# A change to a kernel

A Trainium2 kernel in raw Bass. Each change is traced through the code before it is run; then its result is given, and at the end why.

## The inputs

From the reference program:

~~~python
D_MODEL = 2048
BATCH = 1
SEQ = 256
DEPTH = 1
MLA_HEADS = 8
QK_NOPE = 128
QK_ROPE = 64
V_HEAD = 128
Q_LORA = 512
KV_LORA = 512
ROPE_THETA = 10000.0
SWA_Q_HEADS = 16
SWA_KV_HEADS = 2
SWA_GROUP = SWA_Q_HEADS // SWA_KV_HEADS
SWA_HEAD_DIM = 64
WINDOW = 128
BLOCK = 128
REL_BUCKETS = 32
REL_MAX_DIST = 128
MLP_HIDDEN = 4 * D_MODEL
EPS = 1e-6
MLA_WIDTH = MLA_HEADS * V_HEAD
SWA_WIDTH = SWA_Q_HEADS * SWA_HEAD_DIM
MIX_WIDTH = MLA_WIDTH + SWA_WIDTH
SWA_KV_WIDTH = SWA_KV_HEADS * SWA_HEAD_DIM
IN_WIDTH = Q_LORA + KV_LORA + QK_ROPE + SWA_WIDTH + 2 * SWA_KV_WIDTH
IN_SPLIT_POINTS = (
    Q_LORA,
    Q_LORA + KV_LORA,
    Q_LORA + KV_LORA + QK_ROPE,
    Q_LORA + KV_LORA + QK_ROPE + SWA_WIDTH,
    Q_LORA + KV_LORA + QK_ROPE + SWA_WIDTH + SWA_KV_WIDTH,
)
SGU_WIDTH = D_MODEL // 2
SGU_CHUNK = 128
SGU_GROUPS = 8
SGU_GROUP_DIM = SGU_WIDTH // SGU_GROUPS
HY_WIDTH = D_MODEL // 2
HY_ORDER = 2
HY_SHORT = 3
HY_EMB = 33
HY_BANDS = (HY_EMB - 1) // 2
def setup_inputs(seed=0):
    out = dict(first_inputs(seed))
    for name, value in second_inputs(seed + 1).items():
        if name != "x":
            out[name + "_2"] = value
    return out
def setup_inputs(seed=0):
    import zlib
    import numpy as np
    out = dict(_drawn_inputs(seed))
    spreads = {}
    factors = {'attn_norm': 3.325,
     'q_a_norm': 8.0,
     'kv_a_norm': 6.016,
     'sinks': 8.0,
     'b_ada_2': 8.0,
     'b_in_2': 8.0,
     'sgu_ln_g_2': 192.368,
     'sgu_ln_b_2': 200.0,
     'sgu_b_2': 200.0,
     'hy_conv_w_2': 2.876,
     'hy_conv_b_2': 8.0,
     'hy_w1_2': 7.767,
     'hy_b1_2': 8.0,
     'hy_w2_2': 6.526,
     'hy_b2_2': 8.0,
     'hy_freq_2': 8.0,
     'hy_w3_2': 5.813,
     'hy_skip_2': 2.994,
     'w_branch_b_2': 2.927,
     'b_o_2': 200.0,
     'ln1_b_2': 2.831,
     'b_m1_2': 8.0,
     'b_m2_2': 8.0,
     'ln2_b_2': 2.749,
     'sgu_w_2': 3.071}
    for name, (base, spread) in spreads.items():
        noise = np.random.default_rng([zlib.crc32(name.encode()), seed]).standard_normal(out[name].shape)
        drawn = base * np.exp(spread * noise) if base else spread * noise
        out[name] = __import__('jax').numpy.asarray(drawn.astype(out[name].dtype))
    for name, factor in factors.items():
        out[name] = (out[name] * factor).astype(out[name].dtype)
    return out
~~~

## The kernel

This version passes the check below. Parts that the changes do not touch are left out, as marked.

~~~python
import math
from contextlib import ExitStack
import concourse.bass as bass
import numpy as np
from concourse import mybir
F32 = mybir.dt.float32
F32R = mybir.dt.float32r
I32 = mybir.dt.int32
BF16 = mybir.dt.bfloat16
ALU = mybir.AluOpType
ACT = mybir.ActivationFunctionType
AX = mybir.AxisListType
P = 128
D = 2048
S = 256
NB = S // P
DC = D // P
Q_LORA = 512
KV_LORA = 512
LC = Q_LORA // P
NH = 8
ROPE = 64
HALF = ROPE // 2
SWH = 16
SWD = 64
NPAIR = SWH // 2
# ... lines 27 to 30 left out
HYC = 24
ALPHA = 2.0 ** 0.25
MLA_SCALE = 192.0 ** -0.5
SWA_SCALE = 64.0 ** -0.5
MASKED = -1e30
TILE = 2048
RING = 4
T_IN, T_QB, T_KVB, T_WOUT = 0, 20, 23, 27
# ... lines 39 to 44 stand in the diff
QT, QU = 32, 16
N_ADA = 96
ADA_Q = 12
def stream_order():
    order, a = [("w", w) for w in range(T_MLP1 + 2)], 0
    for step in range(T_MLP1, T_BA):
        order.append(("w", step + 2))
# ... lines 52 to 56 left out
WHERE = {what: n for n, what in enumerate(ORDER)}
QS = QT + ADA_Q
def place(w):
    return WHERE["w", w]
def first_unit(w):
    for t0, t1, u0, steps in (
        (T_IN, T_QB, U_IN, 16), (T_QB, T_WOUT, U_QB, 4), (T_WOUT, T_BA, U_WOUT, 16),
# ... lines 64 to 69 stand in the diff
                return u0 + w - t0, 1, True, 8
            return u0 + 2 * (w - t0), 2, True, 4
COLS = {}
NCOL = 0
for _name, _n in (
    ("attn_norm", 16), ("q_a_norm", 4), ("kv_a_norm", 4), ("mlp_norm", 16), ("final_norm", 16),
    ("b_ada", 96), ("b_in", 72), ("sgu_g", 8), ("sgu_b", 8), ("conv_w", 72), ("conv_b", 24),
# ... lines 77 to 89 left out
def _program(nc, dram, out, ctx):
    names = {}
    def sem(name):
        if name not in names:
            names[name] = ctx.enter_context(nc.semaphore(name))
        return names[name]
# ... lines 96 to 103 left out
    xs = at("xs", [P, DC, 2 * S], F32R, 64 * K)
    resid = at("resid", [P, DC, S], F32, 96 * K)
    H = 112 * K
    hs = at("hs", [P, DC, 2 * S], F32R, H)
    Z = 144 * K
# ... lines 109 to 111 left out
    ident = at("ident", [P, P], F32, o)
# ... lines 113 to 115 left out
    mask = at("mask", [P, 3 * P], F32, o + 1504)
# ... lines 117 to 126 left out
    v_tok = at("v_tok", [P, NB, NH * P], F32, H + 24 * K)
    bias = at("bias", [P, SWH, 3 * P], F32, Z)
    q_nope = at("q_nope", [P, NH, S], F32, Z)
    k_nope = at("k_nope", [P, NH, S], F32, Z + 8 * K)
    v_feat = at("v_feat", [P, NH, S], F32, Z + 16 * K)
    q_swa = at("q_swa", [P, NPAIR, S], F32, Z + 24 * K)
# ... lines 133 to 135 left out
    v_swa = at("v_swa", [P, S], F32, Z + 33 * K)
# ... lines 137 to 143 left out
    vs_tok = at("vs_tok", [P, NB, P], F32, Z + 41 * K)
    prob = at("prob", [P, 2, 3 * P], F32, Z + 42 * K)
    prob_t = at("prob_t", [P, 6, P], F32, Z + 45 * K)
    st = at("st", [P, 32], F32, Z + 48 * K)
# ... lines 148 to 198 left out
    ps = ctx.enter_context(nc.psum_tensor("ps", [P, 8, 512], F32))
    def col(name, i=0, n=1, parts=P):
        return cols[0:parts, bass.ds(i + COLS[name], n)]
    def f(ap):
        return ap.bitcast(F32)
# ... lines 204 to 208 left out
    evac_done = sem("evac_done")
# ... lines 210 to 215 left out
    def _(sp):
# ... lines 217 to 245 left out
        sp.wait_ge(sem("out_stored"), 16 * DC)
    @blk.gpsimd
    def _(pool):
# ... lines 249 to 252 left out
        pool.dma_start(ident[:], dram["ident"]).then_inc(sem("consts_loaded"), 16)
        pool.dma_start(mask[:], dram["window"]).then_inc(sem("consts_loaded"), 16)
        pool.memset(ones[:], 1.0).then_inc(sem("ones_ready"), 1)
        pool.memset(mod[:], 0.0).then_inc(sem("mod_cleared"), 1)
        pool.wait_ge(sem("bias_taken"), 6)
        pool.dma_start(mask[:], dram["causal"]).then_inc(sem("causal_loaded"), 16)
        pool.wait_ge(sem("attn_out"), NPAIR + NH // 2)
# ... lines 260 to 281 left out
    def _(pe):
        def gemm_tile(w, u, rhs, k0, j0, nj, first, last, wpar, upar, off=0, free=None):
# ... lines 284 to 289 left out
            for j in range(nj):
                for c in range(2):
                    a = off + (j * 2 + c) * P
                    o2 = ps[:, 2 * upar + c, :]
                    k = k0 + j
                    def high(stop):
                        return pe.matmul(o2, w_hi[:, wpar, a:a + P], rhs[:, k, :], start=(first and j == 0),
                                         stop=stop)
                    def low():
                        return pe.matmul(o2[:, S:2 * S], w_lo[:, wpar, a:a + P], rhs[:, k, 0:S], start=False,
                                         stop=False)
                    if last and j == nj - 1:
                        low()
                        mm = high(True)
                    else:
                        high(False)
                        mm = low()
            return mm
# ... lines 308 to 314 stand in the diff
                k0 = 0 if starts else 8
                mm = gemm_tile(w, uu + i, rhs, k0, 0, nj, starts, ends, w % 2, (u + i) % 2,
                               off=i * 1024)
            mm.then_inc(tile_done, 1)
        def stats(src, n, first, last, bank=4):
            for i in range(n):
                mm = pe.matmul(ps[:, bank, 0:S], ones[:], src[:, i, :], start=(first and i == 0),
                               stop=(last and i == n - 1))
# ... lines 323 to 327 left out
        def swa_scores(b):
            for h in range(2):
                a = slice(64 * h, 64 * h + 64)
                for c0, qb, kb in ((0, 0, 0), (P, 1, 0), (2 * P, 1, 1)):
                    mm = pe.matmul(ps[:, 4 + h, c0:c0 + P], q_swa[a, b, qb * P:qb * P + P],
                                   k_swa[a, kb * P:kb * P + P], start=True, stop=True)
            return mm
        def mla_scores(b):
            for h in range(2):
                hd = 2 * b + h
                s, r = divmod(hd, 4)
                a = slice(32 * r, 32 * r + 32)
                for c0, qb, n in ((0, 0, P), (P, 1, S)):
                    o2 = ps[:, 4 + h, c0:c0 + n]
                    qc = slice(qb * P, qb * P + P)
                    pe.matmul(o2, q_nope[:, hd, qc], k_nope[:, hd, 0:n], start=True, stop=False)
                    pe.matmul(o2, q_rope[a, 2 * s, qc], k_rope[a, 0, 0:n], start=False, stop=False)
                    mm = pe.matmul(o2, q_rope[a, 2 * s + 1, qc], k_rope[a, 1, 0:n], start=False, stop=True)
            return mm
        def turn_probs():
            for h in range(2):
                for j in range(3):
                    i = 3 * h + j
# ... lines 351 to 360 stand in the diff
            return mm
        def mla_values(b):
# ... lines 363 to 378 stand in the diff
                else:
                    pe.wait_ge(sem("bias_taken"), ch)
                for g in range(4):
                    a = slice(32 * g, 32 * g + 32)
                    for k in range(16):
                        o2 = ps[:, 4 + g, k * SWH:(k + 1) * SWH]
# ... lines 385 to 410 stand in the diff
                pe.wait_ge(sem("scores_taken"), NPAIR)
            stats(sq[:, i], 4, True, True, bank=4 + i).then_inc(sem("c_summed"), 1)
        for w in range(T_QB, T_WOUT):
            if w == T_QB:
                pe.wait_ge(sem("cq_split"), 1)
# ... lines 416 to 450 stand in the diff
        pe.wait_ge(sem("xs_ready"), 2 * (DC // 4))
        def mlp(t0, u0):
            with pe.Fori(0, 4) as q:
                for l in range(QT):
                    if l == QT // 2:
                        pe.wait_ge(evac_done, QU * q + u0 + 4)
                    if l == QT // 2 + 1:
                        pe.wait_ge(evac_done, QU * q + u0 + QU // 2)
                    tile(t0 + l, xs if l < QT // 2 else hs, l, q)
        mlp(T_MLP1, U_MLP1)
# ... lines 461 to 463 left out
        pe.wait_ge(sem("xs_ready"), 3 * (DC // 4))
        for w in range(T_Z, T_BA):
            tile(w, xs)
            if w == T_Z + 9:
                pe.wait_ge(evac_done, U_Z + 4)
# ... lines 469 to 500 left out
        for i in range(4):
# ... lines 502 to 514 left out
            for m in range(4):
                src = m // 2
                o2 = ps[:, m, :]
# ... lines 518 to 530 left out
            for m in range(4):
                o2 = ps[:, 4 + m, :]
# ... lines 533 to 571 left out
        pe.wait_ge(sem("xs_ready"), 4 * (DC // 4))
# ... lines 573 to 575 left out
    def _(act):
        done = [0]
        def link(ins):
            ins.then_inc(sem("act_step"), 1)
            done[0] += 1
            act.wait_ge(sem("act_step"), done[0])
        def split(w, q=None, places=0):
            n = place(w)
            land = 16 * (n // RING + 1)
            act.wait_ge(loaded[n % RING], land if q is None else 16 * (places // RING) * q + land)
            if q is not None:
                act.wait_ge(tile_done, QT * q + w - 1)
            elif w >= 2:
                act.wait_ge(tile_done, w - 1)
            act.activation(w_hi[:, w % 2, :], stage[:, n % RING, :], ACT.Copy).then_inc(hi_ready, 1)
        def take_cross(u, w, q=None):
            act.wait_ge(tile_done, w + 1 if q is None else QT * q + w + 1)
            if q is not None or u >= 2:
                act.wait_ge(evac_done, u - 1 if q is None else QU * q + u - 1)
            b = 2 * (u % 2)
            act.activation(tev[:, u % 2], ps[:, b:b + 2, S:2 * S], ACT.Copy).then_inc(cross_ready, 1)
# ... lines 597 to 609 left out
        for g in range(4):
            for i in range(4 * g, 4 * g + 4):
                act.activation(xs[:, i, 0:S], resid[:, i, :], ACT.Copy, scale=col("attn_norm", i)).then_inc(
# ... lines 613 to 620 left out
        def softmax_exp(b):
            act.wait_ge(sem("max_ready"), b + 1)
            for h in range(2):
                for j, a in ((0, slice(0, P)), (1, slice(P, 3 * P))):
                    i = 2 * h + j
                    act.activation(prob[:, h, a], prob[:, h, a], ACT.Exp, bias=st[:, 10 + i:11 + i],
                                   accum_out=st[:, 14 + i:15 + i]).then_inc(sem("exp_done"), 1)
        def take_turned(b):
            act.wait_ge(sem("probs_turned"), b + 1)
            if b:
                act.wait_ge(sem("values_ready"), b)
            act.activation(prob_t[:, 0:4], ps[:, 6, :].rearrange("p (a b) -> p a b", b=P), ACT.Copy).then_inc(
                sem("probs_t_ready"), 1)
            act.activation(prob_t[:, 4:6], ps[:, 7, 0:2 * P].rearrange("p (a b) -> p a b", b=P), ACT.Copy).then_inc(
                sem("probs_t_ready"), 1)
        def latent(i):
            act.wait_ge(evac_done, U_IN + 8 + 2 * i)
            act.activation(sq[:, i], c_raw[:, 4 * i:4 * i + 4, :], ACT.Square).then_inc(sem("c_squared"), 1)
# ... lines 639 to 666 stand in the diff
            split(w + 2)
# ... lines 668 to 684 stand in the diff
                take_cross(u, w)
            if w == T_WOUT + 4:
                act.wait_ge(sem("c_loaded"), 16)
                act.activation(cond[:], c_row[:], ACT.Exp, scale=-1.0).then_inc(sem("cond_exp"), 1)
        squares("m_squared", "m_summed", lambda g: act.wait_ge(evac_done, U_MLP1 - 8 + 2 * (g + 1)))
        root()
        for g in range(4):
            act.wait_ge(sem("m_scaled"), g + 1)
            for i in range(4):
                act.activation(xs[:, 4 * g + i, 0:S], nrm[:, g % 2, i, :], ACT.Copy,
                               scale=col("mlp_norm", 4 * g + i)).then_inc(sem("xs_hi"), 1)
        def mlp_quarter(q, t0, u0, ups, places):
            for l in range(QT):
                if not isinstance(q, int) or t0 + l + 2 + QT * q < N_TILES:
                    split(t0 + l + 2, q, places)
                if l % 2:
                    j = l // 2
                    take_cross(u0 + j, t0 + l, q)
                    if j < QU // 2:
                        act.wait_ge(squared, QU // 2 * q + ups + j + 1)
                        act.activation(hs[:, 2 * j:2 * j + 2, 0:S], tev[:, j % 2], ACT.Copy).then_inc(act_hi, 1)
        with act.Fori(0, 4) as q:
            mlp_quarter(q, T_MLP1, U_MLP1, 0, QS)
        squares("f_squared", "f_summed", lambda g: act.wait_ge(evac_done, U_Z))
        root()
        for g in range(4):
            act.wait_ge(sem("nrm_ready"), g + 1)
            act.activation(xs[:, 4 * g:4 * g + 4, 0:S], nrm[:, g % 2], ACT.Copy).then_inc(sem("nrm_hi"), 1)
        for w in range(T_Z, T_BA):
            split(w + 2)
            u, nu, ends, _ = first_unit(w)
            i = u - U_Z
            if ends:
                take_cross(u, w)
                if i < 24:
                    act.wait_ge(sem("z_ready"), i + 1)
                    if i < 4:
                        dst, fn = z_v[:, 2 * i:2 * i + 2, :], ACT.Gelu
                    elif i < 8:
                        dst, fn = z_u[:, 2 * i - 8:2 * i - 6, :], ACT.Gelu
                    elif i < 16:
                        dst, fn = mixacc[:, 2 * i - 16:2 * i - 14, :], ACT.Sigmoid
                    else:
                        dst, fn = gate_b[:, 2 * i - 32:2 * i - 30, :], ACT.Sigmoid
                    act.activation(dst, tev[:, u % 2], fn).then_inc(evac_done, 1)
# ... lines 730 to 735 left out
            if w in (T_Z + 14, T_Z + 16):
                j = (w - T_Z - 14) // 2
                act.wait_ge(sem("vn_turned"), j + 1)
                act.activation(vn_tok[:, j].rearrange("p (a b) -> p a b", a=2), ps[:, 6:8, :], ACT.Copy).then_inc(
                    sem("vn_taken"), 1)
            if w == T_Z + 19:
                act.wait_ge(sem("gated"), 1)
                act.activation(y_a[:, :, 0:S], z_v[:], ACT.Copy).then_inc(sem("ya_hi"), 1)
# ... lines 744 to 753 left out
        act.activation(f_hi[:], f_raw[:], ACT.Copy).then_inc(sem("dft_hi"), 1)
        act.activation(g_hl[:, :, 0:S], g_raw[:], ACT.Copy).then_inc(sem("dft_hi"), 1)
        act.activation(f_nyq[:], n_raw[:], ACT.Copy).then_inc(sem("dft_hi"), 1)
        act.wait_ge(sem("delta_loaded"), 16)
        for i in range(4):
            half, n = divmod(i, 2)
            if n == 0:
                if half:
                    act.wait_ge(sem("filters_split"), 2)
                for j in range(NB):
                    act.activation(win[:, j, :], delta[:, half * 512:half * 512 + 512], ACT.Exp,
                                   scale=col("negt", j)).then_inc(sem("win_ready"), 1)
# ... lines 766 to 823 left out
    def _(dve):
        done = [0]
        def link(ins):
            ins.then_inc(sem("vec_step"), 1)
            done[0] += 1
            dve.wait_ge(sem("vec_step"), done[0])
        tt, ts, stt = dve.tensor_tensor, dve.tensor_scalar, dve.scalar_tensor_tensor
        def split(w, q=None):
            n = place(w)
            dve.wait_ge(hi_ready, w + 1 if q is None else QT * q + w + 1)
            tt(w_lo[:, w % 2, :], stage[:, n % RING, :], f(w_hi[:, w % 2, :]), ALU.subtract).then_inc(lo_ready, 1)
# ... lines 835 to 848 left out
        def gather(u, q=None, bias=None):
            uu = u if q is None else QU * q + u
            dve.wait_ge(cross_ready, uu + 1)
            if q is not None or u >= 2:
                dve.wait_ge(evac_done, uu - 1)
            t = tev[:, u % 2]
            if bias is None:
                tt(t, banks(u, 0), t, ALU.add).then_inc(psum_free, 1)
            else:
                for c in range(2):
                    ins = stt(t[:, c, :], banks(u, 0)[:, c, :], bias(c), t[:, c, :], ALU.add, ALU.add)
                ins.then_inc(psum_free, 1)
# ... lines 861 to 866 left out
        for i in range(DC):
# ... lines 868 to 870 left out
            ins = stt(xs[:, i, S:2 * S], resid[:, i, :], col("attn_norm", i), f(xs[:, i, 0:S]), ALU.mult,
                      ALU.subtract)
            if i % 4 == 3:
                ins.then_inc(sem("xs_ready"), 1)
# ... lines 875 to 884 left out
        tt(rel_part[:, 2], rel[:, 0], rel_part[:, 1], ALU.subtract).then_inc(sem("rel_split"), 1)
        def turn_back(dst, src, n, shift, signal):
            link(ts(n, src, 1.0 / (2 * math.pi), shift, ALU.mult, ALU.add))
            link(ts(n, n, magic, -magic, ALU.add, ALU.add))
            link(stt(dst, n, -two_pi_1, src, ALU.mult, ALU.add))
            link(stt(dst, n, -two_pi_2, dst, ALU.mult, ALU.add))
            link(stt(dst, n, -two_pi_3, dst, ALU.mult, ALU.add))
            link(ts(dst, dst, 2 * math.pi * shift, 3.1415925, ALU.add, ALU.min))
            ts(dst, dst, -3.1415925, None, ALU.max).then_inc(signal, 1)
        link(ts(ang[:], pos_f[:], col("inv"), None, ALU.mult))
# ... lines 895 to 926 stand in the diff
                dst = (c_q, c_kv)[i]
                ins = stt(dst[:, c, S:2 * S], c_raw[:, 4 * i + c, :], col(("q_a_norm", "kv_a_norm")[i], c),
# ... lines 929 to 935 stand in the diff
                i = u - U_IN
                if i == 0:
                    tt(k_swa[:], t[:, 0, :], r_x[:], ALU.mult)
                    tt(v_swa[:], t[:, 1, :], r_x[:], ALU.mult).then_inc(evac_done, 1)
                else:
                    if i < 5:
                        dst = q_swa[:, 2 * i - 2:2 * i, :]
                    elif i == 5:
                        dst = k_rope[:]
# ... lines 945 to 952 stand in the diff
                a = (kb * 2 + half) * 16
                pk = posk_f[:, a:a + 16].unsqueeze(2).broadcast_to([P, 16, P])
# ... lines 955 to 976 stand in the diff
            link_all = [tt(rope_tmp[:, 0, :], x1, cos[:], ALU.mult), tt(rope_tmp[:, 1, :], x2, sin[:], ALU.mult),
                        tt(rope_tmp[:, 2, :], x2, cos[:], ALU.mult)]
            link(tt(rope_tmp[:, 3, :], x1, sin[:], ALU.mult))
            tt(x1, rope_tmp[:, 0, :], rope_tmp[:, 1, :], ALU.subtract)
            link(tt(x2, rope_tmp[:, 2, :], rope_tmp[:, 3, :], ALU.add))
            if signal is not None:
                dve.nop().then_inc(signal, 1)
        rope(k_rope[:, 0, :], k_rope[:, 1, :], sem("rope_done"))
# ... lines 985 to 987 left out
        dve.nop().then_inc(sem("c_taken"), 2)
        for w in range(T_QB, T_WOUT):
            split(w + 2)
            u0, nu, ends, _ = first_unit(w)
            for u in range(u0, u0 + nu):
                t = gather(u)
                i = u - U_QB
                if i < 4:
                    dst = q_nope[:, 2 * i:2 * i + 2, :]
# ... lines 997 to 1017 stand in the diff
                t = gather(u)
                c = 2 * (u - U_WOUT)
                tt(resid[:, c:c + 2, :], t, resid[:, c:c + 2, :], ALU.add).then_inc(evac_done, 1)
            if w == T_WOUT + 6:
                dve.wait_ge(sem("cond_exp"), 1)
                link(ts(cond[:], cond[:], 1.0, None, ALU.add))
            if w == T_WOUT + 8:
                link(dve.reciprocal(cond[:], cond[:]))
            if w == T_WOUT + 10:
                dve.wait_ge(sem("mod_cleared"), 1)
                link(tt(cond[:], cond[:], c_row[:], ALU.mult))
        dve.wait_ge(evac_done, U_MLP1)
        dve.wait_ge(sem("m_summed"), 4)
        rsqrt(4, D, EPS, vb[:], 4)
        for g in range(5):
# ... lines 1033 to 1036 left out
            if g:
                for i in range(4 * g - 4, 4 * g):
                    dve.wait_ge(sem("xs_hi"), DC + i + 1)
                    ins = stt(xs[:, i, S:2 * S], nrm[:, (g - 1) % 2, i % 4, :], col("mlp_norm", i),
                              f(xs[:, i, 0:S]), ALU.mult, ALU.subtract)
                ins.then_inc(sem("xs_ready"), 1)
        def condition(w, q=None):
            n = place(w) + 1
            kind, a = ORDER[n]
            if kind == "a":
# ... lines 1047 to 1049 left out
                dst = mod[:, a:a + 1] if q is None else mod[:, bass.ds(ADA_Q * q + a, 1)]
                stt(src, src, 1.0, cond[:], ALU.mult, ALU.mult, accum_out=dst).then_inc(ada_mac, 1)
        def mlp_quarter(q, t0, u0, ups, second):
            for l in range(QT):
# ... lines 1054 to 1057 left out
                if l % 2:
                    j = l // 2
                    u = u0 + j
                    if j < QU // 2:
                        bias = (lambda c: col("b_m1", 16 * q + 2 * j + c)) if second else None
# ... lines 1063 to 1065 left out
                        tt(hs[:, 2 * j:2 * j + 2, S:2 * S], t, f(hs[:, 2 * j:2 * j + 2, 0:S]),
                           ALU.subtract).then_inc(evac_done, 1)
                    else:
                        t = gather(u, q)
                        c = 2 * j - QU
                        if second:
                            for i in range(2):
                                ins = stt(resid[:, c + i, :], t[:, i, :], mod[:, 80 + c + i:81 + c + i],
                                          resid[:, c + i, :], ALU.mult, ALU.add)
                        else:
                            ins = tt(resid[:, c:c + 2, :], t, resid[:, c:c + 2, :], ALU.add)
                        ins.then_inc(evac_done, 1)
# ... lines 1078 to 1082 left out
        dve.wait_ge(evac_done, U_Z)
# ... lines 1084 to 1089 left out
        def modulate(g, sh, sc):
            if g >= 2:
                dve.wait_ge(sem("xs_ready"), (8 if sh == 0 else 12) + g - 1)
            for i in range(4 * g, 4 * g + 4):
                ins = ts(nrm[:, g % 2, i % 4, :], resid[:, i, :], mod[:, sc + i:sc + i + 1],
# ... lines 1095 to 1167 left out
        for i in range(4):
# ... lines 1169 to 1190 left out
            for c in range(4):
                k = 4 * half + c
                ins = stt(z_h[:, k, :], z_h[:, k, :], col("skip", 8 * n + k), conv_t[:, c, :], ALU.mult, ALU.add)
# ... lines 1194 to 1203 left out
        for w in range(T_BB, T_WO):
# ... lines 1205 to 1209 left out
            tt(t, t, mixacc[:, c:c + 2, :], ALU.add).then_inc(sem("mix_ready"), 1)
            dve.wait_ge(sem("mix_hi"), u - U_BB + 1)
            tt(xs[:, c:c + 2, S:2 * S], t, f(xs[:, c:c + 2, 0:S]), ALU.subtract).then_inc(evac_done, 1)
        for w in range(T_WO, T_MLP2):
            split(w + 2)
            u, nu, ends, _ = first_unit(w)
            if ends:
                c = 2 * (u - U_WO)
                t = gather(u, None, lambda i: col("b_o", c + i))
                for i in range(2):
                    ins = stt(resid[:, c + i, :], t[:, i, :], mod[:, 32 + c + i:33 + c + i], resid[:, c + i, :],
                              ALU.mult, ALU.add)
                ins.then_inc(evac_done, 1)
        def layer_norm(name, g_, b_, k, each):
            dve.wait_ge(sem(name + "_meaned"), 1)
            link(ts(va[:], ps[:, 4, 0:S], 1.0 / D, None, ALU.mult))
            for g in range(4):
                tt(resid[:, 4 * g:4 * g + 4, :], resid[:, 4 * g:4 * g + 4, :], over(va, 4),
                   ALU.subtract).then_inc(sem(name + "_centered"), 1)
            dve.wait_ge(sem(name + "_summed"), 4)
            rsqrt(5, D, LN_EPS, vb[:], k)
            for g in range(4):
                link(tt(resid[:, 4 * g:4 * g + 4, :], resid[:, 4 * g:4 * g + 4, :], over(vb, 4), ALU.mult))
                for i in range(4 * g, 4 * g + 4):
                    ins = ts(resid[:, i, :], resid[:, i, :], col(g_, i), col(b_, i), ALU.mult, ALU.add)
                    if name == "ln2":
                        ins.then_inc(sem("out_ready"), 1)
# ... lines 1237 to 1241 left out
        dve.wait_ge(evac_done, U_MLP2)
        layer_norm("ln1", "ln1_g", "ln1_b", 7, None)
        modulated_lo(3, 4)
        for i in range(DC):
            ins = ts(resid[:, i, :], resid[:, i, :], ALPHA, g2b[:, i:i + 1], ALU.mult, ALU.add)
# ... lines 1247 to 1250 left out
        dve.wait_ge(evac_done, U_MLP2 + 4 * QU)
        layer_norm("ln2", "ln2_g", "ln2_b", 8, None)
def tiles_of(w, n_units, rows):
    steps = rows // P
    t = w.reshape(steps, P, n_units, 2 * P)
    if steps == 16:
        t = t.reshape(2, 8, P, n_units, 2 * P).transpose(3, 0, 2, 1, 4)
    elif steps == 8:
        t = t.transpose(2, 1, 0, 3)
    else:
        t = t.reshape(4, P, n_units // 2, 2, 2 * P).transpose(2, 1, 3, 0, 4)
    return t.reshape(-1, P, TILE)
def columns(v):
    return v.reshape(-1, P).T
def lay_out(a):
    f32 = np.float32
    w = a["w_in"][0]
    cq, ckv, kr, q_s, k_s, v_s = np.split(w, np.cumsum([Q_LORA, KV_LORA, ROPE, SWH * SWD, P]), axis=1)
    pair = np.arange(SWH).reshape(2, NPAIR).T.reshape(-1)
    q_s = q_s.reshape(D, SWH, SWD)[:, pair].reshape(D, -1)
    kr = np.concatenate([np.tile(kr[:, :HALF], (1, 4)), np.tile(kr[:, HALF:], (1, 4))], axis=1)
    w_in = np.concatenate([k_s, v_s, q_s, kr, cq, ckv], axis=1)
# ... lines 1273 to 1288 stand in the diff
                             *mlp(a["w_m1_2"], a["w_m2_2"])])
    ada = np.ascontiguousarray(a["w_ada_2"][0].T).reshape(N_ADA, P, TILE)
    stream = np.empty((N_TILES + N_ADA, P, TILE), f32)
    at = np.array([place(i) for i in range(N_TILES)])
    stream[at[:len(first)]] = first
    stream[at[len(first):]] = second
    stream[[WHERE["a", i] for i in range(N_ADA)]] = ada
    pos = a["positions"].reshape(S)
    key = (np.arange(4)[None, :, None] * 64 + np.arange(4)[:, None, None] * 16 + np.arange(16)).reshape(4, 64)
    rel = a["rel_bias"][:, pair]
    rel = np.stack([rel, np.concatenate([np.zeros((1, SWH), f32), rel[:-1]])], axis=1)
# ... lines 1300 to 1319 left out
    before = np.where(k > q, 0.0, MASKED).astype(f32)
# ... lines 1321 to 1364 left out
~~~

## The check

Each version is built for the chip and then run in the instruction-level simulator with its race detector on. The run must end, and the outputs must be finite and agree with the reference within bounds. A version can fail by a data race, a semaphore race, a deadlock, NaN or inf, wrong values, a read of memory that it has not written, or a refusal by the build. The simulator fills memory that was never written with NaN and refuses most reads of bytes that still belong to an earlier tile.

## Change 1, to the kernel above

~~~diff
--- before.py
+++ after.py
@@ -39,6 +39,8 @@
 T_MLP1 = 43
 T_Z = 171
 T_BA, T_BB, T_WO, T_MLP2 = 243, 251, 259, 275
+SWA_0, MLA_0 = 9, T_WOUT
+LAST_PAIR = NPAIR + NH // 2
 N_TILES = 403
 U_IN, U_QB, U_KVB, U_WOUT, U_MLP1, U_Z = 0, 10, 16, 24, 32, 96
 U_BA, U_BB, U_WO, U_MLP2 = 132, 140, 148, 156
@@ -64,6 +66,8 @@
         (T_BA, T_WO, U_BA, 8), (T_WO, N_TILES, U_WO, 16),
     ):
         if t0 <= w < t1:
+            if T_WOUT <= w < T_WOUT + 4:
+                return u0 + (w - t0) % 2, 1, w - t0 >= 2, 8
             if steps == 16:
                 return u0 + (w - t0) // 2, 1, (w - t0) % 2 == 1, 8
             if steps == 8:
@@ -308,7 +312,10 @@
         def tile(w, rhs, l=None, q=None, need=None):
             wl = w if q is None else l
             u, nu, ends, nj = first_unit(w)
-            starts = nu == 2 or nj == 8 and (first_unit(w - 1)[0] != u if w else True)
+            if T_WOUT <= w < T_WOUT + 4:
+                starts = not ends
+            else:
+                starts = nu == 2 or nj == 8 and (first_unit(w - 1)[0] != u if w else True)
             uu = u if q is None else u + QU * q
             pe.wait_ge(lo_ready, (w if q is None else w + QT * q) + 1)
             for i in range(nu):
@@ -351,10 +358,10 @@
                     mm = pe.transpose(ps[:, 6 + i // 4, (i % 4) * P:(i % 4) * P + P], prob[:, h, j * P:j * P + P],
                                       ident[:])
             return mm
-        def swa_values():
+        def swa_values(b):
             for h in range(2):
                 a = slice(64 * h, 64 * h + 64)
-                o2 = ps[64 * h:64 * h + 64, 6, :]
+                o2 = ps[64 * h:64 * h + 64, 7, S:2 * S]
                 pe.matmul(o2[:, 0:P], vs_tok[:, 0, a], prob_t[:, 3 * h, :], start=True, stop=True)
                 pe.matmul(o2[:, P:S], vs_tok[:, 0, a], prob_t[:, 3 * h + 1, :], start=True, stop=False)
                 mm = pe.matmul(o2[:, P:S], vs_tok[:, 1, a], prob_t[:, 3 * h + 2, :], start=False, stop=True)
@@ -363,16 +370,28 @@
             for h in range(2):
                 hd = 2 * b + h
                 a = slice(hd * P, hd * P + P)
-                o2 = ps[:, 6 + h, :]
-                pe.matmul(o2[:, 0:P], v_tok[:, 0, a], prob_t[:, 3 * h, :], start=True, stop=True)
-                pe.matmul(o2[:, P:S], v_tok[:, 0, a], prob_t[:, 3 * h + 1, :], start=True, stop=False)
-                mm = pe.matmul(o2[:, P:S], v_tok[:, 1, a], prob_t[:, 3 * h + 2, :], start=False, stop=True)
+                first, second = ps[:, 4 + h, 3 * P:4 * P], ps[:, 7, S + h * P:S + h * P + P]
+                pe.matmul(first, v_tok[:, 0, a], prob_t[:, 3 * h, :], start=True, stop=True)
+                pe.matmul(second, v_tok[:, 0, a], prob_t[:, 3 * h + 1, :], start=True, stop=False)
+                mm = pe.matmul(second, v_tok[:, 1, a], prob_t[:, 3 * h + 2, :], start=False, stop=True)
             return mm
+        def attend(b, scores, values, first, last):
+            if b > first:
+                pe.wait_ge(sem("probs_t_ready"), 2 * b)
+                if b >= 2:
+                    pe.wait_ge(sem("attn_out"), b - 1)
+                values(b - 1).then_inc(sem("values_ready"), 1)
+            if b < last:
+                pe.wait_ge(sem("probs_ready"), b + 1)
+                turn_probs().then_inc(sem("probs_turned"), 1)
+            if b + 1 < last:
+                pe.wait_ge(sem("scores_taken"), b + 1)
+                scores(b + 1).then_inc(sem("scores_ready"), 1)
         pe.wait_ge(sem("xs_ready"), DC // 4)
         for w in range(T_IN, T_QB):
             tile(w, xs)
-            if 1 <= w <= 6:
-                ch = w - 1
+            if 2 <= w <= 7:
+                ch = w - 2
                 pe.wait_ge(sem("steps_ready"), ch + 1)
                 if ch == 0:
                     pe.wait_ge(sem("rel_split"), 1)
@@ -385,26 +404,20 @@
                         for i in range(3):
                             mm = pe.matmul(o2, steps[a, k, :], rel_part[a, i, :], start=(i == 0), stop=(i == 2))
                 mm.then_inc(sem("bias_summed"), 1)
-            if w == 10:
-                pe.wait_ge(evac_done, U_IN + 5)
+            if w == SWA_0 - 1:
+                pe.wait_ge(evac_done, U_IN + 2)
                 pe.wait_ge(sem("bias_taken"), 6)
                 for j in range(NB):
-                    mm = pe.transpose(ps[:, 7, j * P:j * P + P], v_swa[:, j * P:j * P + P], ident[:])
+                    mm = pe.transpose(ps[:, 7, S + j * P:S + j * P + P], v_swa[:, j * P:j * P + P], ident[:])
                 mm.then_inc(sem("vs_turned"), 1)
                 swa_scores(0).then_inc(sem("scores_ready"), 1)
-            if 11 <= w < 11 + NPAIR:
-                b = w - 11
-                pe.wait_ge(sem("probs_ready"), b + 1)
-                if b:
-                    pe.wait_ge(sem("attn_out"), b)
-                else:
+            if SWA_0 <= w <= SWA_0 + NPAIR:
+                b = w - SWA_0
+                if b == 0:
+                    pe.wait_ge(evac_done, U_IN + 5)
+                if b == 1:
                     pe.wait_ge(sem("vs_taken"), 1)
-                turn_probs().then_inc(sem("probs_turned"), 1)
-                if b + 1 < NPAIR:
-                    pe.wait_ge(sem("scores_taken"), b + 1)
-                    swa_scores(b + 1).then_inc(sem("scores_ready"), 1)
-                pe.wait_ge(sem("probs_t_ready"), 2 * (b + 1))
-                swa_values().then_inc(sem("values_ready"), 1)
+                attend(b, swa_scores, swa_values, 0, NPAIR)
         for i in range(2):
             pe.wait_ge(sem("c_squared"), i + 1)
             if i == 0:
@@ -416,35 +429,37 @@
             if w == T_KVB:
                 pe.wait_ge(sem("ckv_split"), 1)
             tile(w, c_q if w < T_KVB else c_kv)
-        for j in range(NB):
-            if j == 0:
-                pe.wait_ge(evac_done, U_WOUT)
-                pe.wait_ge(sem("attn_out"), NPAIR)
-            else:
-                pe.wait_ge(sem("v_taken"), j)
-            for h in range(NH):
-                mm = pe.transpose(ps[:, 6 + h // 4, (h % 4) * P:(h % 4) * P + P], v_feat[:, h, j * P:j * P + P],
-                                  ident[:])
-            mm.then_inc(sem("v_turned"), 1)
-        pe.wait_ge(sem("rope_done"), 2)
-        pe.wait_ge(sem("c_taken"), 2)
-        mla_scores(0).then_inc(sem("scores_ready"), 1)
-        for b in range(NH // 2):
-            pe.wait_ge(sem("probs_ready"), NPAIR + b + 1)
-            if b == 0:
+            if w in (MLA_0 - 3, MLA_0 - 2):
+                j = w - (MLA_0 - 3)
+                pe.wait_ge(evac_done, U_QB + 8 + 2 * j)
+                if j == 0:
+                    pe.wait_ge(sem("attn_out"), NPAIR)
+                else:
+                    pe.wait_ge(sem("v_taken"), 1)
+                for h in range(4):
+                    for t in range(NB):
+                        mm = pe.transpose(ps[:, 6 + t, h * P:h * P + P], v_feat[:, 4 * j + h, t * P:t * P + P], ident[:])
+                mm.then_inc(sem("v_turned"), 1)
+            if w == MLA_0 - 1:
+                pe.wait_ge(sem("rope_done"), 2)
+                pe.wait_ge(sem("c_taken"), 2)
                 pe.wait_ge(sem("v_taken"), 2)
-            else:
-                pe.wait_ge(sem("attn_out"), NPAIR + b)
-            turn_probs().then_inc(sem("probs_turned"), 1)
-            if b + 1 < NH // 2:
-                pe.wait_ge(sem("scores_taken"), NPAIR + b + 1)
-                mla_scores(b + 1).then_inc(sem("scores_ready"), 1)
-            pe.wait_ge(sem("probs_t_ready"), 2 * (NPAIR + b + 1))
-            mla_values(b).then_inc(sem("values_ready"), 1)
-        pe.wait_ge(sem("attn_out"), NPAIR + NH // 2)
-        pe.wait_ge(sem("swa_split"), 1)
+                pe.wait_ge(evac_done, U_QB + 12)
+                mla_scores(0).then_inc(sem("scores_ready"), 1)
+        latent_scores = lambda b: mla_scores(b - NPAIR)
+        latent_values = lambda b: mla_values(b - NPAIR)
         for w in range(T_WOUT, T_MLP1):
+            if w == T_WOUT:
+                pe.wait_ge(sem("swa_split"), 1)
+            if w == T_WOUT + 2:
+                for b in range(2, NH // 2 + 1):
+                    attend(NPAIR + b, latent_scores, latent_values, NPAIR, LAST_PAIR)
+                pe.wait_ge(sem("attn_out"), LAST_PAIR)
             tile(w, xs)
+            if w < T_WOUT + 2:
+                if w == T_WOUT:
+                    pe.wait_ge(evac_done, U_WOUT)
+                attend(NPAIR + w - T_WOUT, latent_scores, latent_values, NPAIR, LAST_PAIR)
         for g in range(4):
             pe.wait_ge(sem("m_squared"), g + 1)
             stats(sq[:, g % 2], 4, g == 0, g == 3).then_inc(sem("m_summed"), 1)
@@ -639,28 +654,32 @@
             for c in range(LC):
                 act.activation((c_q, c_kv)[i][:, c, 0:S], c_raw[:, 4 * i + c, :], ACT.Copy,
                                scale=col(("q_a_norm", "kv_a_norm")[i], c)).then_inc(sem("c_hi"), 1)
+        def swa_out(b):
+            act.wait_ge(sem("values_ready"), b + 1)
+            act.activation(q_swa[:, b, :], ps[:, 7, S:2 * S], ACT.Copy).then_inc(sem("attn_out"), 1)
         for w in range(T_IN, T_QB):
+            b = w - SWA_0
+            if 2 <= b <= NPAIR + 1:
+                swa_out(b - 2)
+            if 1 <= b <= NPAIR:
+                take_turned(b - 1)
             split(w + 2)
+            if 0 <= b < NPAIR:
+                softmax_exp(b)
+                act.activation(st[:, 22:26], st[:, 18:22], ACT.Exp).then_inc(sem("sink_exp"), 1)
             u, nu, ends, _ = first_unit(w)
             if ends:
                 take_cross(u, w)
-            if w == 10:
+            if w == SWA_0 - 1:
                 act.wait_ge(sem("vs_turned"), 1)
-                act.activation(vs_tok[:], ps[:, 7, 0:S].rearrange("p (a b) -> p a b", b=P), ACT.Copy).then_inc(
+                act.activation(vs_tok[:], ps[:, 7, S:2 * S].rearrange("p (a b) -> p a b", b=P), ACT.Copy).then_inc(
                     sem("vs_taken"), 1)
-            if 11 <= w < 11 + NPAIR:
-                b = w - 11
-                softmax_exp(b)
-                act.activation(st[:, 22:26], st[:, 18:22], ACT.Exp).then_inc(sem("sink_exp"), 1)
-                take_turned(b)
-                act.wait_ge(sem("values_ready"), b + 1)
-                act.activation(q_swa[:, b, :], ps[:, 6, 0:S], ACT.Copy).then_inc(sem("attn_out"), 1)
             if w == 17:
                 latent(0)
         latent(1)
         act.wait_ge(tile_done, T_QB)
         act.wait_ge(sem("attn_out"), NPAIR)
-        act.activation(xs[:, NH:DC, 0:S], q_swa[:], ACT.Copy).then_inc(sem("swa_hi"), 1)
+        act.activation(xs[:, 0:NH, 0:S], q_swa[:], ACT.Copy).then_inc(sem("swa_hi"), 1)
         root()
         root()
         for w in range(T_QB, T_WOUT):
@@ -668,17 +687,32 @@
             u, nu, ends, _ = first_unit(w)
             for i in range(nu):
                 take_cross(u + i, w)
-        for j in range(NB):
-            act.wait_ge(sem("v_turned"), j + 1)
-            act.activation(v_tok[:, j].rearrange("p (a b) -> p a b", a=2), ps[:, 6:8, :], ACT.Copy).then_inc(
-                sem("v_taken"), 1)
-        for b in range(NPAIR, NPAIR + NH // 2):
-            softmax_exp(b)
-            take_turned(b)
+            if w in (MLA_0 - 3, MLA_0 - 2):
+                j = w - (MLA_0 - 3)
+                act.wait_ge(sem("v_turned"), j + 1)
+                act.activation(v_tok[:, :, 4 * j * P:4 * (j + 1) * P], ps[:, 6:8, :], ACT.Copy).then_inc(
+                    sem("v_taken"), 1)
+        def mla_out(b):
             act.wait_ge(sem("values_ready"), b + 1)
-            h = 2 * (b - NPAIR)
-            act.activation(xs[:, h:h + 2, 0:S], ps[:, 6:8, 0:S], ACT.Copy).then_inc(sem("y_hi_ready"), 1)
+            h = NH + 2 * (b - NPAIR)
+            act.activation(xs[:, h:h + 2, 0:P], ps[:, 4:6, 3 * P:4 * P], ACT.Copy)
+            act.activation(xs[:, h:h + 2, P:S], ps[:, 7, S:2 * S].rearrange("p (a b) -> p a b", a=2),
+                           ACT.Copy).then_inc(sem("y_hi_ready"), 1)
         for w in range(T_WOUT, T_MLP1):
+            if w < T_WOUT + 2:
+                b = NPAIR + w - MLA_0
+                if b > NPAIR:
+                    take_turned(b - 1)
+                split(w + 2)
+                softmax_exp(b)
+                continue
+            if w == T_WOUT + 2:
+                for b in range(NPAIR + 2, LAST_PAIR + 2):
+                    mla_out(b - 2)
+                    if b <= LAST_PAIR:
+                        take_turned(b - 1)
+                    if b < LAST_PAIR:
+                        softmax_exp(b)
             split(w + 2)
             u, nu, ends, _ = first_unit(w)
             if ends:
@@ -895,32 +929,30 @@
         turn_back(sin[:], ang[:], turns[:], 0.0, sem("angle_ready"))
         turn_back(cos[:], ang[:], turns[:], 0.25, sem("angle_ready"))
         dve.wait_ge(sem("consts_loaded"), 32)
-        def softmax(b, scale, add, swa):
+        def softmax_max(b, scale, add, swa):
             dve.wait_ge(sem("scores_ready"), b + 1)
             if b:
                 dve.wait_ge(sem("probs_turned"), b)
             stt(prob[:], ps[:, 4:6, 0:3 * P], scale, add, ALU.mult, ALU.add).then_inc(sem("scores_taken"), 1)
             dve.wait_ge(sem("scores_taken"), b + 1)
-            link(dve.tensor_reduce(st[:, 0:6].rearrange("p (h j) -> p h j", h=2),
-                                   prob[:].rearrange("p h (j k) -> p h j k", j=3), AX.X, ALU.max))
-            mx = st[:, 0:6].rearrange("p (h j) -> p h j", h=2)
             m = st[:, 6:10].rearrange("p (h j) -> p h j", h=2)
-            dve.tensor_copy(m[:, :, 0:1], mx[:, :, 0:1])
-            link(tt(m[:, :, 1:2], mx[:, :, 1:2], mx[:, :, 2:3], ALU.max))
+            dve.tensor_reduce(m[:, :, 0:1], prob[:, :, 0:P], AX.X, ALU.max)
+            link(dve.tensor_reduce(m[:, :, 1:2], prob[:, :, P:3 * P], AX.X, ALU.max))
             if swa:
                 sk = col("sinks", 2 * b, 2).unsqueeze(2).broadcast_to([P, 2, 2])
                 link(tt(m, m, sk, ALU.max))
                 tt(st[:, 18:22].rearrange("p (h j) -> p h j", h=2), sk, m, ALU.subtract)
             ts(st[:, 10:14], st[:, 6:10], -1.0, None, ALU.mult).then_inc(sem("max_ready"), 1)
+        def softmax_norm(b, swa):
             dve.wait_ge(sem("exp_done"), 4 * (b + 1))
             if swa:
                 dve.wait_ge(sem("sink_exp"), b + 1)
                 link(tt(st[:, 14:18], st[:, 14:18], st[:, 22:26], ALU.add))
             link(dve.reciprocal(st[:, 26:30], st[:, 14:18]))
-            for h in range(2):
-                ts(prob[:, h, 0:P], prob[:, h, 0:P], st[:, 26 + 2 * h:27 + 2 * h], None, ALU.mult)
-                ins = ts(prob[:, h, P:3 * P], prob[:, h, P:3 * P], st[:, 27 + 2 * h:28 + 2 * h], None, ALU.mult)
-            ins.then_inc(sem("probs_ready"), 1)
+            r = st[:, 26:30].rearrange("p (h j) -> p h j", h=2)
+            tt(prob[:, :, 0:P], prob[:, :, 0:P], r[:, :, 0:1].broadcast_to([P, 2, P]), ALU.mult)
+            tt(prob[:, :, P:3 * P], prob[:, :, P:3 * P], r[:, :, 1:2].broadcast_to([P, 2, 2 * P]),
+               ALU.mult).then_inc(sem("probs_ready"), 1)
         def latent(i):
             for c in range(LC):
                 dve.wait_ge(sem("c_hi"), LC * i + c + 1)
@@ -929,7 +961,12 @@
                           f(dst[:, c, 0:S]), ALU.mult, ALU.subtract)
             ins.then_inc(sem(("cq_split", "ckv_split")[i]), 1)
         for w in range(T_IN, T_QB):
+            b = w - SWA_0
+            if 0 <= b < NPAIR:
+                softmax_max(b, SWA_SCALE, bias[:, 2 * b:2 * b + 2, :], True)
             split(w + 2)
+            if 0 <= b < NPAIR:
+                softmax_norm(b, True)
             u, nu, ends, _ = first_unit(w)
             if ends:
                 t = gather(u)
@@ -945,8 +982,16 @@
                     else:
                         dst = c_raw[:, 2 * i - 12:2 * i - 10, :]
                     tt(dst, t, over(r_x, 2), ALU.mult).then_inc(evac_done, 1)
-            if w < 6:
-                ch = w
+            if 2 <= w <= 7:
+                ch = w - 2
+                dve.wait_ge(sem("bias_summed"), ch + 1)
+                for g in range(4):
+                    a = ch * 64 + g * 16
+                    ins = tt(bias[:, :, a:a + 16], ps[:, 4 + g, 0:16 * SWH].rearrange("p (k h) -> p h k", h=SWH),
+                             mask[:, a:a + 16].unsqueeze(1).broadcast_to([P, SWH, 16]), ALU.add)
+                ins.then_inc(sem("bias_taken"), 1)
+            if 1 <= w <= 6:
+                ch = w - 1
                 part, half = divmod(ch, 2)
                 qb, kb = ((0, 0), (1, 0), (1, 1))[part]
                 pq = pos_f[:, qb * P:qb * P + P].unsqueeze(1).broadcast_to([P, 16, P])
@@ -955,22 +1000,11 @@
                 if ch:
                     dve.wait_ge(sem("bias_summed"), ch)
                 stt(steps[:], pq, col("thr"), pk, ALU.subtract, ALU.is_ge).then_inc(sem("steps_ready"), 1)
-            if 1 <= w <= 6:
-                ch = w - 1
-                dve.wait_ge(sem("bias_summed"), ch + 1)
-                for g in range(4):
-                    a = ch * 64 + g * 16
-                    ins = tt(bias[:, :, a:a + 16], ps[:, 4 + g, 0:16 * SWH].rearrange("p (k h) -> p h k", h=SWH),
-                             mask[:, a:a + 16].unsqueeze(1).broadcast_to([P, SWH, 16]), ALU.add)
-                ins.then_inc(sem("bias_taken"), 1)
-            if 11 <= w < 11 + NPAIR:
-                b = w - 11
-                softmax(b, SWA_SCALE, bias[:, 2 * b:2 * b + 2, :], True)
             if w == 17:
                 latent(0)
         latent(1)
         dve.wait_ge(sem("swa_hi"), 1)
-        tt(xs[:, NH:DC, S:2 * S], q_swa[:], f(xs[:, NH:DC, 0:S]), ALU.subtract).then_inc(sem("swa_split"), 1)
+        tt(xs[:, 0:NH, S:2 * S], q_swa[:], f(xs[:, 0:NH, 0:S]), ALU.subtract).then_inc(sem("swa_split"), 1)
         dve.wait_ge(sem("swa_split"), 1)
         dve.wait_ge(sem("angle_done"), 2)
         def rope(x1, x2, signal):
@@ -997,21 +1031,35 @@
                 elif i < 6:
                     dst = q_rope[:, 2 * i - 8:2 * i - 6, :]
                 elif i < 10:
-                    dst = k_nope[:, 2 * i - 12:2 * i - 10, :]
+                    dst = v_feat[:, 2 * i - 12:2 * i - 10, :]
                 else:
-                    dst = v_feat[:, 2 * i - 20:2 * i - 18, :]
+                    dst = k_nope[:, 2 * i - 20:2 * i - 18, :]
                 tt(dst, t, over(r_q if i < 6 else r_kv, 2), ALU.mult).then_inc(evac_done, 1)
                 if i in (4, 5):
                     dve.wait_ge(evac_done, u + 1)
                     rope(dst[:, 0, :], dst[:, 1, :], sem("rope_done") if i == 5 else None)
         dve.wait_ge(sem("causal_loaded"), 16)
-        for b in range(NPAIR, NPAIR + NH // 2):
-            softmax(b, MLA_SCALE, mask[:].unsqueeze(1).broadcast_to([P, 2, 3 * P]), False)
+        causal = mask[:].unsqueeze(1).broadcast_to([P, 2, 3 * P])
+        def mla_lo(b):
             dve.wait_ge(sem("y_hi_ready"), b - NPAIR + 1)
-            h = 2 * (b - NPAIR)
-            tt(xs[:, h:h + 2, S:2 * S], ps[:, 6:8, 0:S], f(xs[:, h:h + 2, 0:S]), ALU.subtract).then_inc(
-                sem("attn_out"), 1)
+            h = NH + 2 * (b - NPAIR)
+            tt(xs[:, h:h + 2, S:S + P], ps[:, 4:6, 3 * P:4 * P], f(xs[:, h:h + 2, 0:P]), ALU.subtract)
+            tt(xs[:, h:h + 2, S + P:2 * S], ps[:, 7, S:2 * S].rearrange("p (a b) -> p a b", a=2),
+               f(xs[:, h:h + 2, P:S]), ALU.subtract).then_inc(sem("attn_out"), 1)
         for w in range(T_WOUT, T_MLP1):
+            if w < T_WOUT + 2:
+                b = NPAIR + w - MLA_0
+                softmax_max(b, MLA_SCALE, causal, False)
+                split(w + 2)
+                softmax_norm(b, False)
+                continue
+            if w == T_WOUT + 2:
+                for b in range(NPAIR + 2, LAST_PAIR + 2):
+                    if b < LAST_PAIR:
+                        softmax_max(b, MLA_SCALE, causal, False)
+                    mla_lo(b - 2)
+                    if b < LAST_PAIR:
+                        softmax_norm(b, False)
             split(w + 2)
             u, nu, ends, _ = first_unit(w)
             if ends:
@@ -1273,16 +1321,17 @@
     qb = a["w_q_b"][0].reshape(Q_LORA, NH, P + ROPE)
     rope = qb[:, :, P:].reshape(Q_LORA, 2, 4, 2, HALF).transpose(0, 1, 3, 2, 4).reshape(Q_LORA, -1)
     w_qb = np.concatenate([qb[:, :, :P].reshape(Q_LORA, -1), rope], axis=1)
-    kvb = a["w_kv_b"][0].reshape(KV_LORA, NH, 2, P).transpose(0, 2, 1, 3).reshape(KV_LORA, -1)
+    kvb = a["w_kv_b"][0].reshape(KV_LORA, NH, 2, P)[:, :, ::-1].transpose(0, 2, 1, 3).reshape(KV_LORA, -1)
     wo = a["w_out"][0]
-    wo = np.concatenate([wo[:NH * P], wo[NH * P:].reshape(SWH, SWD, D)[pair].reshape(-1, D)], axis=0)
+    wo = tiles_of(np.concatenate([wo[NH * P:].reshape(SWH, SWD, D)[pair].reshape(-1, D), wo[:NH * P]], axis=0), 8, D)
+    wo[[1, 2]] = wo[[2, 1]]
     def mlp(up, down):
         up, down = up[0], down[0]
         for q in range(4):
             yield tiles_of(up[:, q * D:(q + 1) * D], 8, D)
             yield tiles_of(down[q * D:(q + 1) * D], 8, D)
     first = np.concatenate([tiles_of(w_in, 10, D), tiles_of(w_qb, 6, Q_LORA), tiles_of(kvb, 8, KV_LORA),
-                            tiles_of(wo, 8, D), *mlp(a["w_up"], a["w_down"])])
+                            wo, *mlp(a["w_up"], a["w_down"])])
     order = np.r_[D // 2:D, 0:D // 2, D // 2 * 5:D // 2 * 5 + 2 * D, D:D // 2 * 5]
     second = np.concatenate([tiles_of(a["w_in_2"][0][:, order], 36, D), tiles_of(a["w_branch_a_2"][0], 8, D // 2),
                              tiles_of(a["w_branch_b_2"][0], 8, D // 2), tiles_of(a["w_o_2"][0], 8, D),
~~~

### Trace

1. Hunks in order.
 - Constants `SWA_0 = 9`, `MLA_0 = 27`, `LAST_PAIR = 12`.
 - `first_unit` and `tile`: the first four w_out tiles run as units 24, 25, 24, 25.
 - `swa_values`: output moves to bank 7, columns 256:512.
 - `mla_values`: output moves to banks 4 and 5, columns 384:512, and bank 7, columns 256:512.
 - `attend`: new PE pipeline over probs_t_ready, attn_out, probs_ready, scores_taken.
 - PE loops: bias moves one step later, SWA starts at w=9, v transposes move into w=24 and 25, MLA attention into w_out.
 - ACT: `swa_out`, `mla_out`, `take_turned` a trip later, xs halves swapped.
 - DVE: softmax split in two, reductions by slice, v_feat before k_nope, `mla_lo`.
 - Host: kvb and wo reordered.

2. w_out tiles. `u0 + (w - t0) % 2` gives w=27→24, 28→25, 29→24, 30→25, with ends at 29 and 30; `starts = not ends` gives k0 = 0, 0, 8, 8. On the host, `tiles_of` orders unit0 half0, unit0 half1, unit1 half0, unit1 half1; `wo[[1, 2]] = wo[[2, 1]]` gives u0h0, u1h0, u0h1, u1h1. Units 24 and 25 accumulate in separate bank pairs (0,1 and 2,3), so one start cannot clear the other's written bits. w=31 gives unit 26, and `first_unit(30)[0]` is 25, so it starts. Half 0 now multiplies xs[:, 0:8], which holds SWA, and wo puts the SWA rows first. These agree.

3. kvb order. `[:, :, ::-1]` puts v first. Units 16..19 (i=6..9) go to `v_feat[:, 2*i-12...]`, heads 0..7; units 20..23 (i=10..13) go to `k_nope[:, 2*i-20...]`. At w=24 PE waits evac_done 18, so heads 0..3 exist; at w=25 it waits 20 and v_taken 1. The ACT copy places bank 6+t, column h*P at `v_tok[:, t, (4j+h)*P]`, as `mla_values` reads it. At w=26 PE waits evac_done 22, which covers k_nope heads 0..3; the rest is covered by `pe.wait_ge(evac_done, U_WOUT)` before scores(1).

4. Bias shift. DVE posts steps ch0 at w=1; PE sums it at w=2; DVE at w=2 takes ch0, then posts ch1. Last: w=7 takes ch5, bias_taken 6, and PE at w=8 waits for it. tile(2) needs lo_ready 3, given by DVE's split(2) at w=0, so no cycle forms.

5. Does the SWA pipeline deadlock?
 - w=8: PE transposes v and issues scores(0).
 - w=9: DVE softmax_max(0), split(11); ACT split(11) needs tile_done 10, and tile(9) precedes attend(0) on PE. ACT exp(0), DVE norm(0), gather(4) give evac_done 5, which PE awaits before turn_probs(0).
 - w=10: ACT take_turned(0); PE attend(1) runs values(0), turn(1), scores(2).
 - w=17: PE runs values(7) alone, after probs_t_ready 16 and attn_out 7.
 - w=18: ACT swa_out(7) gives attn_out 8. Everything drains.

6. MLA chain. attend(8) follows tile 27, attend(9) follows tile 28, and attend(10..12) precede tile 29. ACT's split(29) at w=27 needs tile_done 28, which PE reaches before attend(8). DVE at b=10 runs softmax_max(10) then mla_lo(8), needing y_hi_ready 1 from mla_out(8), which needs values_ready 9 from attend(9). No cycle. The final wait is attn_out 12, reached by mla_lo(11).

7. Scratch reuse. exp(b) overwrites st[:, 14:18] only after max_ready b+1, issued on DVE after norm(b-1). prob_t is rewritten after `act.wait_ge(sem("values_ready"), b)`. `r[:, :, 0:1].broadcast_to` is a zero-step read. The new reductions send [P,2,128] to [P,2,1]; one output per row, and the Trainium skill does not say that a trailing 1 is refused.

8. Bank 7 in SWA. Question: can PE write bank 7 while ACT reads it? In attend(b), `values(b - 1).then_inc(values_ready)` writes columns 256:512, then `pe.wait_ge(sem("probs_ready"), b + 1)` and `turn_probs()` writes banks 6 and 7, with i=4,5 landing in bank 7, columns 0:256. ACT's swa_out(b-1) waits only values_ready b and reads `ps[:, 7, S:2 * S]`.
 Take b=2. PE issues values(1), then needs probs_ready 3, which comes from norm(2), which needs ACT's softmax_exp(2) at w=11. swa_out(1) is at the head of ACT's w=12 trip, after softmax_exp(2), a sink exp and a take_cross. PE next waits attn_out 2 in attend(3), after turn_probs(2). Hence nothing orders turn_probs(2) with swa_out(1): the exp releases both. Columns differ, but bank and quadrants are the same. The Trainium skill's PSUM page says such a TensorE write beside a ScalarE read raises a collision, disjoint columns included, and asks for guarding by bank × quadrant.

9. Is it hidden in any trip? The first occurrence is b=1: turn_probs(1) needs norm(1), which needs exp(1) at w=10; swa_out(0) is at the head of w=11, after exp(1) and the sink exp. Same shape, so it recurs each trip. The removed code read values from bank 6 and PE had `pe.wait_ge(sem("attn_out"), b)` before the next turn_probs; that wait now stands a trip later and guards only `values`.

10. MLA sharing. attend(b) runs values(b-1), turn_probs(b), then scores(b+1) into banks 4 and 5, columns 0:384, after scores_taken b+1. mla_out(b-1) on ACT reads banks 4 and 5, columns 384:512, and bank 7, waiting only values_ready b; mla_lo reads them too. For b=9, scores(10) and mla_out(8) have no edge. values(8) beside softmax_max(9)'s `stt` read of banks 4,5 also has none, since attend(9) waits only attn_out 8; from b=10 on, attn_out b-1 comes from mla_lo(b-2), behind softmax_max(b) on DVE, so that pair closes. By bytes all of these are disjoint; by bank they are not.

11. Weighing. Arithmetic, layouts, waits and counts hold, and no byte-level overlap without an order was found. What stands is same-bank access by PE against ACT and DVE with no semaphore between, first at swa_out(0) beside turn_probs(1) in bank 7. If the detector judged PSUM by byte address alone the version would pass; by the bank rule it should be reported as a PSUM bank conflict. The forecast is a data race.

Verdict before the run: it fails with a data race (chance of passing: 40 in 100).

### Result

The version failed with a data race.

~~~text
PsumBankConflict: PSUM bank conflict (core 0): PE WRITE(ps) and the earlier Activation READ(ps) both use PSUM bank 7, partitions 0-31, and nothing orders them: the earlier instruction is Activation instruction #55 and engine PE is only synchronized with Activation instructions through #54.
Prior Instruction I-10520 : ACT Activation wait:S[values_ready]>=1 out=[dt.float32@q_swa_75_set:[[2048, 128], [1, 256]]] in=[dt.float32@ps_set+3840:[[4096, 128], [1, 256]], 0, 1, 0] func=ActivationFunctionType.Copy  update:S[attn_out]++1
Current Instruction I-2581 :  PE Matmult out=[dt.float32@ps_set+3584:[[4096, 128], [1, 128]]] in=[dt.float32@ident_56_set:[[128, 128], [1, 128]], dt.float32@prob_88_set+512:[[768, 128], [1, 128]]] start_tensor_calc=True stop_tensor_calc=True is_transpose=True tile_size=(128, 128) tile_position=(0, 0) 
~~~

## Trying a fix

Steps 8 and 9 found it: `turn_probs(1)` writes bank 7 while Activation #55, `swa_out(0)`, reads it; PE is ordered only through #54. Step 10 names the MLA siblings. PE must wait for attn_out b, and MLA copies need an earlier place, since waiting for today's `mla_lo(8)` would deadlock.

~~~diff
--- before.py
+++ after.py
@@ -379,8 +379,10 @@
             if b > first:
                 pe.wait_ge(sem("probs_t_ready"), 2 * b)
-                if b >= 2:
-                    pe.wait_ge(sem("attn_out"), b - 1)
+                if NPAIR < b < last:
+                    pe.wait_ge(sem("scores_taken"), b + 1)
                 values(b - 1).then_inc(sem("values_ready"), 1)
             if b < last:
+                if b:
+                    pe.wait_ge(sem("attn_out"), b)
                 pe.wait_ge(sem("probs_ready"), b + 1)
                 turn_probs().then_inc(sem("probs_turned"), 1)
@@ -706,12 +708,13 @@
                 split(w + 2)
                 softmax_exp(b)
+                if b > NPAIR:
+                    mla_out(b - 1)
                 continue
             if w == T_WOUT + 2:
-                for b in range(NPAIR + 2, LAST_PAIR + 2):
-                    mla_out(b - 2)
-                    if b <= LAST_PAIR:
-                        take_turned(b - 1)
+                for b in range(NPAIR + 2, LAST_PAIR + 1):
+                    take_turned(b - 1)
                     if b < LAST_PAIR:
                         softmax_exp(b)
+                    mla_out(b - 1)
             split(w + 2)
             u, nu, ends, _ = first_unit(w)
@@ -1053,12 +1056,13 @@
                 split(w + 2)
                 softmax_norm(b, False)
+                if b > NPAIR:
+                    mla_lo(b - 1)
                 continue
             if w == T_WOUT + 2:
-                for b in range(NPAIR + 2, LAST_PAIR + 2):
+                for b in range(NPAIR + 2, LAST_PAIR + 1):
                     if b < LAST_PAIR:
                         softmax_max(b, MLA_SCALE, causal, False)
-                    mla_lo(b - 2)
-                    if b < LAST_PAIR:
                         softmax_norm(b, False)
+                    mla_lo(b - 1)
             split(w + 2)
             u, nu, ends, _ = first_unit(w)
~~~

Every `turn_probs(b)` and `scores(b + 1)` now follows the readers of `values(b - 1)`, and MLA values follow the scores read in banks 4 and 5. `mla_out(b - 1)` follows `softmax_exp(b)`, and `mla_lo(b - 1)` follows `softmax_norm(b)`, so no wait needs later PE work, and attn_out still ends at 12. The main risk is an overlap at a left-out address, such as the earlier `v_tok` writes. Passing is more likely than not. Chance of passing: 77 in 100.

The patched version passed the check.

The run confirms that the added order clears the reported conflict and that the regrouped trips end without deadlock; the patched version was not run on a chip. It cures the fault. It gives up the overlap of `turn_probs(b)` with the copy-out of b-1, and in MLA the reads deferred by a trip. The `scores_taken` wait and the moved MLA copies, which answer step 10, were not tested alone, and the first run never reached those conflicts.

## Why change 1 failed

The rule that decides is bank × quadrant and not bytes: the message names bank 7 and partitions 0-31, which are one quadrant, and the rule stands in the Trainium skill's PSUM page. Before the change, `pe.wait_ge(sem("attn_out"), b)` and its MLA twin with `NPAIR + b` stood before the next `turn_probs()`, so `turn_probs()` never wrote banks 6 and 7 while a result waited there.

That page reports collision and wrong reads for TensorE writes beside ScalarE reads at disjoint columns too, so a run on the chip would raise the error and could read wrong values when the two overlap; that was not tried.

The trace in hindsight. The forecast was right. Step 8 found the missing order and step 9 named the first pair. Steps 8 and 9 are the deciding ones and hold. Step 7 gives the input of both new reductions as [P,2,128], but the second reads `prob[:, :, P:3 * P]`, which is [P,2,256]; the verdict does not rest on it. The result settles the doubt in step 11: between two engines the detector judges PSUM by bank and quadrant, not by byte address. Step 10's further conflicts in banks 4 and 5 were not reached by the failing run; the patched version keeps the shared banks and orders the accesses by `attn_out` and `scores_taken`. Step 7's doubt whether the reductions' trailing 1 is refused is settled for the build and the simulator: the failing version was built, and its run passed `softmax_max(0)`, on which `swa_out(0)` depends.

To carry over. When a software pipeline delays the read-out of a PSUM result by a trip, check for every later access, read or write, by another engine to that bank in the same 32-partition quadrants, other columns included, that it is ordered after the read. The reader's own signal gives that order, and so does one that a later compute instruction of the reader's queue posts; a signal posted before the read in that queue does not.
